# A change to a kernel

A Trainium2 kernel in Tile. Each change is traced through the code before it is run; then its result is given, and at the end why.

## The inputs

From the reference program:

~~~python
D_MODEL = 1024
BATCH = 1
SEQ = 1024
DEPTH = 1
CHUNK = 64
Q_BLOCK = 128
D_MIX = D_MODEL
MLA_HEADS = 4
MLA_NOPE = 128
MLA_ROPE = 64
MLA_V = 128
MLA_WIDTH = MLA_HEADS * MLA_V
Q_LORA = 384
KV_LORA = 256
ROPE_BASE = 10000.0
RWKV_HEAD = 64
RWKV_WIDTH = D_MIX - MLA_WIDTH
RWKV_HEADS = RWKV_WIDTH // RWKV_HEAD
DECAY_LORA = 64
AAA_LORA = 64
GATE_LORA = 128
MLA_COLS = Q_LORA + KV_LORA + MLA_ROPE
RWKV_COLS = 3 * RWKV_WIDTH + DECAY_LORA + AAA_LORA + GATE_LORA
IN_COLS = MLA_COLS + RWKV_COLS
D_FF = 2816
NORM_EPS = 1e-6
GN_EPS = 64e-5
N_MOD = 9
kernel_name = "hybrid_mla_rwkv7_macaron_adaln"
_first_inputs = setup_inputs
_narrow_inputs = setup_inputs
~~~

## The kernel

This version passes the check below. Parts that the changes do not touch are left out, as marked.

~~~python
import math
from contextlib import ExitStack
import numpy as np
import concourse.bacc as bacc
import concourse.bass as bass
import concourse.tile as tile
from concourse import bass_utils, mybir
from concourse._compat import with_exitstack
from concourse.masks import make_identity
F32 = mybir.dt.float32
F32R = mybir.dt.float32r
I32 = mybir.dt.int32
AF = mybir.ActivationFunctionType
ALU = mybir.AluOpType
AX = mybir.AxisListType
PSUM = bass.MemoryType.PSUM
DRAM = bass.MemoryType.DRAM
P = 128
D = 1024
S = 1024
HB = 512
ND = D // P
DFF = 2816
NF = DFF // P
GROUPS = (4, 4, 4, 4, 3, 3)
EPS = 1e-6
GN_EPS = 64e-5
QL = 384
KVL = 256
NH = 4
NJ = 4
L = 64
NCH = S // L
MLA_COLS = QL + KVL + 64
KAPPA = math.exp(-0.5)
SCALE = (128 + 64) ** -0.5
PV_ROWS = (
# ... lines 38 to 42 left out
class Ctx:
    pass
def split(k, src, hi, lo, eng="act"):
    if eng == "act":
        k.nc.scalar.copy(out=hi, in_=src)
    elif eng == "pool":
        k.nc.gpsimd.tensor_copy(out=hi, in_=src)
    else:
        k.nc.vector.tensor_copy(out=hi, in_=src)
    k.nc.vector.tensor_tensor(out=lo, in0=src, in1=hi.bitcast(F32), op=ALU.subtract)
def mm3(k, out, lh, ll, rh, rl, first, last):
    k.nc.tensor.matmul(out, lhsT=lh, rhs=rh, start=first, stop=False)
    k.nc.tensor.matmul(out, lhsT=lh, rhs=rl, start=False, stop=False)
    k.nc.tensor.matmul(out, lhsT=ll, rhs=rh, start=False, stop=last)
def banks(k, stack, **tags):
    assert sum(n for n, _ in tags.values()) == 8
    k.psum = stack.enter_context(k.tc.tile_pool(name="psum", bufs=1, space=PSUM, reuse_waits="tile"))
    k.bank = {name: (tag, n) for tag, (n, names) in tags.items() for name in names.split()}
def ps(k, name):
    tag, n = k.bank[name]
    return k.psum.tile([P, HB], F32, name="ps_" + name, tag=tag, bufs=n)
def conditioning(k, pool):
    nc = k.nc
    crow = pool.tile([ND, P], F32, name="crow", tag="draw", bufs=2)
    nc.sync.dma_start(out=crow, in_=k.I["c"][0].rearrange("(r p) -> r p", p=P))
    k.cact = k.const.tile([P, ND], F32, name="cact")
    t = ps(k, "rows")
    nc.tensor.transpose(t[:, :ND], crow, k.ident[:ND, :ND])
    nc.scalar.activation(out=k.cact, in_=t[:, :ND], func=AF.Silu)
def load_vectors(k, pool):
    nc = k.nc
    k.off = {}
    rows = pool.tile([96, P], F32, name="rows", tag="sg", bufs=2)
    nc.gpsimd.memset(rows, 0.0)
    at = 0
# ... lines 78 to 85 left out
    brow = pool.tile([72, P], F32, name="brow", tag="sg", bufs=2)
    nc.scalar.dma_start(out=brow, in_=k.I["b_mod"][0].rearrange("(r p) -> r p", p=P))
    return rows, brow
def turn_vectors(k, rows, brow):
    nc = k.nc
    k.pv = k.const.tile([P, 96], F32, name="pv")
    k.bmod = k.const.tile([P, 72], F32, name="bmod")
    t = ps(k, "rows")
    nc.tensor.transpose(t[:, :96], rows, k.ident[:96, :96])
    nc.vector.tensor_copy(out=k.pv, in_=t[:, :96])
    t = ps(k, "brow")
    nc.tensor.transpose(t[:, :72], brow, k.ident[:72, :72])
    nc.vector.tensor_copy(out=k.bmod, in_=t[:, :72])
def vec(k, name, n=None, first=0):
    n = dict(PV_ROWS)[name] if n is None else n
    at = k.off[name] + first
    return k.pv[:, at : at + n]
def mod_load(k, pool, v, kt, tags, b=None):
    rows = k.I["w_mod"][0, kt * P : (kt + 1) * P, v * D : (v + 1) * D]
    if tags:
        w = pool.tile([P, D], F32, name="wmod", tag=tags[kt % len(tags)], bufs=4)
    else:
        w = pool.tile([P, HB], F32, name="wmod", tag="wm", bufs=k.wm)
        rows = rows[:, b * HB : (b + 1) * HB]
    k.nc.sync.dma_start(out=w, in_=rows)
    return w
def mod_finish(k, v, then):
    m = k.mod[:, v, :]
    k.nc.vector.tensor_tensor(out=m, in0=m, in1=k.bmod[:, v * 8 : (v + 1) * 8], op=ALU.add)
    if then:
        then()
def mod_steps(k, pool, v, then=None, tags=None):
    nc = k.nc
    acc = []
    def load(kt, b):
        if not acc:
            t = pool.tile([P, D], F32, name="macc", tag="macc", bufs=1)
            acc.extend((t[:, :HB], t[:, HB:]))
        w = mod_load(k, pool, v, kt, tags, b)
        parts = ((acc[0], w[:, :HB]), (acc[1], w[:, HB:])) if tags else ((acc[b], w),)
        c = k.cact[:, kt : kt + 1]
        for s, x in parts:
            if kt == 0:
                nc.vector.tensor_scalar(out=s, in0=x, scalar1=c, scalar2=None, op0=ALU.mult)
            else:
                nc.vector.scalar_tensor_tensor(out=s, in0=x, scalar=c, in1=s, op0=ALU.mult, op1=ALU.add)
    def finish():
        for b in range(2):
            t = ps(k, "mod")
            for i in range(4):
                nc.tensor.transpose(t[:, i * P : (i + 1) * P], acc[b][:, i * P : (i + 1) * P], k.ident)
            nc.vector.tensor_reduce(
                out=k.mod[:, v, 4 * b : 4 * b + 4], in_=t.rearrange("p (a q) -> p a q", q=P), axis=AX.X, op=ALU.add
            )
        mod_finish(k, v, then)
# ... lines 141 to 159 left out
def gain(k, name, v):
    nc = k.nc
    nc.vector.scalar_tensor_tensor(
        out=k.gs[name], in0=k.mod[:, v, :], scalar=1.0, in1=vec(k, name), op0=ALU.add, op1=ALU.mult
    )
class SumSq:
    def __init__(self, k, pool, eng=None):
        self.k, self.pool, self.eng = k, pool, eng or k.nc.gpsimd
        self.acc = pool.tile([P, HB], F32, name="nacc", tag="nacc", bufs=1)
        self.first = True
    def add(self, h):
        nc = self.k.nc
        if self.first:
            nc.scalar.activation(out=self.acc, in_=h, func=AF.Square)
            self.first = False
        else:
            sq = self.pool.tile([P, HB], F32, name="nsq", tag="wm", bufs=self.k.wm)
            nc.scalar.activation(out=sq, in_=h, func=AF.Square)
            self.eng.tensor_tensor(out=self.acc, in0=self.acc, in1=sq, op=ALU.add)
def rstd(k, pool, ss):
    nc = k.nc
    t = ps(k, "norm")
    nc.tensor.matmul(t, lhsT=k.ones, rhs=ss.acc, start=True, stop=True)
    r = pool.tile([P, HB], F32, name="nr", tag="nr", bufs=1)
    nc.scalar.activation(out=r, in_=t, func=AF.Sqrt, scale=1.0 / D, bias=k.eps)
    nc.vector.reciprocal(out=r, in_=r)
    return r
def norm_mod(k, pool, r, h, half, name, sh, u):
    nc = k.nc
    for d in range(ND):
        t = pool.tile([P, HB], F32, name="nt", tag="wm", bufs=k.wm)
# ... lines 191 to 202 left out
def u_tiles(k, pool, halves=(0, 1)):
    out = [[None, None] for _ in range(ND)]
    for a in halves:
        for d in range(ND):
            out[d][a] = tuple(pool.tile([P, HB], F32R, name=f"u{d}_{a}{s}", tag=f"u{d}_{a}{s}") for s in "hl")
    return out
def h_tiles(k, pool):
    return [[pool.tile([P, HB], F32, name=f"h{d}_{a}", tag=f"h{d}_{a}") for a in range(2)] for d in range(ND)]
def load_x(k, pool, a):
    x = []
    for b in range(4):
        t0 = a * HB + b * P
        x.append([pool.tile([P, HB], F32, name="x", tag=("hh", "hl")[a], bufs=9) for _ in range(2)])
        for q in range(2):
            k.nc.sync.dma_start(out=x[b][q], in_=k.I["x"][0, t0 : t0 + P, q * HB : (q + 1) * HB])
    return x
def turn_x(k, x, h, a, ss):
    nc = k.nc
    for d in range(ND):
        t = ps(k, "x")
        for b in range(4):
            c = slice((d % 4) * P, (d % 4 + 1) * P)
            nc.tensor.transpose(t[:, b * P : (b + 1) * P], x[b][d // 4][:, c], k.ident)
        if d % 2:
            nc.scalar.copy(out=h[d][a], in_=t)
        else:
            nc.vector.tensor_copy(out=h[d][a], in_=t)
        ss.add(h[d][a])
def ffn(k, u, h, wg, wu, wd, gt, pool, final, done, background=(), first=None):
    nc = k.nc
    background = list(background)
    def weights(f):
        out = []
        for w in (wg, wu):
            raw = pool.tile([P, ND, P], F32, name="wraw", tag="wraw", bufs=2)
            nc.sync.dma_start(out=raw, in_=w[0, :, f * P : (f + 1) * P].rearrange("(a p) q -> p a q", p=P))
            hi = pool.tile([P, ND, P], F32R, name="wh", tag="wh", bufs=4)
            lo = pool.tile([P, ND, P], F32R, name="wl", tag="wl", bufs=4)
            split(k, raw, hi, lo)
            out.append((hi, lo))
        return out
    def up(f, a, w, hid):
        p2 = []
        for hi, lo in w:
            t = ps(k, "up")
            for d in range(ND):
                uh, ul = u[d][a]
                mm3(k, t, hi[:, d, :], lo[:, d, :], uh, ul, d == 0, d == ND - 1)
            p2.append(t)
        s = pool.tile([P, HB], F32, name="sg", tag="sg", bufs=2)
        nc.scalar.activation(out=s, in_=p2[0], func=AF.Silu)
        nc.vector.tensor_tensor(out=s, in0=s, in1=p2[1], op=ALU.mult)
        hh = pool.tile([P, HB], F32R, name="hh", tag="hh", bufs=9)
        hl = pool.tile([P, HB], F32R, name="hl", tag="hl", bufs=9)
        split(k, s, hh, hl)
        hid[f, a] = (hh, hl)
    def down(f0, n, hid, d, halves, last):
        raw = pool.tile([P, 4, P], F32, name="draw", tag="draw", bufs=2)
        src = wd[0, f0 * P : (f0 + n) * P, d * P : (d + 1) * P].rearrange("(a p) q -> p a q", p=P)
        nc.sync.dma_start(out=raw[:, :n, :], in_=src)
        hi = pool.tile([P, 4, P], F32R, name="dh", tag="dh", bufs=2)
        lo = pool.tile([P, 4, P], F32R, name="dl", tag="dl", bufs=2)
# ... lines 265 to 303 left out
def half_gate(k, v):
    k.nc.vector.tensor_scalar(out=k.mod[:, v, :], in0=k.mod[:, v, :], scalar1=0.5, scalar2=None, op0=ALU.mult)
def store_out(k, pool, ss, h, half, gb):
# ... lines 307 to 311 left out
    r = pool.tile([P, 4], F32, name="fr", tag="fr", bufs=2)
    nc.scalar.activation(out=r, in_=t[:, :4], func=AF.Sqrt, scale=1.0 / D, bias=k.eps)
    nc.vector.reciprocal(out=r, in_=r)
    for b in range(4):
        for q in range(2):
# ... lines 317 to 319 left out
            o = pool.tile([P, HB], F32, name="o", tag="wm", bufs=k.wm)
# ... lines 321 to 326 left out
MAGIC = 12582912.0
NP2 = NCH // 2
HL = L // 2
def pieces(v, bits, n):
    out = []
    for _ in range(n - 1):
        q = 2.0 ** (math.floor(math.log2(v)) - bits + 1)
        p = math.floor(v / q) * q
        out.append(p)
        v -= p
    return out + [float(np.float32(v))]
def trig(k, pool, a):
    nc = k.nc
    tl = lambda name: pool.tile([P, HB], F32, name=name, tag="wm", bufs=k.wm)
    pi = pool.tile([P, HB], I32, name="pi", tag="wm", bufs=k.wm)
    nc.sync.dma_start(out=pi, in_=k.I["positions"][0:1, a * HB : (a + 1) * HB].broadcast_to([P, HB]))
    r = pool.tile([P, HB], F32, name="tr_r", tag="nr", bufs=1)
# ... lines 344 to 360 left out
def scratch(k, pool):
    d = lambda name, *shape: [pool.tile([P, *shape], F32, name=f"{name}{a}") for a in range(2)]
    k.hD = d("hD", ND, HB)
    k.sinD = d("sinD", HB)
    k.cosD = d("cosD", HB)
    k.arD = d("arD", NJ, 8, P)
    k.bkD = d("bkD", NJ, 8, P)
    k.m3D = [pool.tile([P, 8, 2, L], F32, name=f"m3D{c}") for c in range(NCH)]
    k.akD = [pool.tile([P, 8, L], F32, name=f"akD{p}") for p in range(NP2)]
    k.vD = d("vD", NJ, HB)
    k.boD = d("boD", NJ, HB)
    k.lgD = d("lgD", NJ, HB)
    k.xD = [pool.tile([8 * 8, L, L], F32, name=f"xD{g}") for g in range(2)]
    k.tD = [pool.tile([8 * 8, HL, HL], F32, name=f"tD{g}") for g in range(2)]
    k.fD = [pool.tile([8 * 8, L, L], F32, name=f"fD{g}") for g in range(2)]
def win_weights(k, pool, cols):
    nc = k.nc
    raw = pool.tile([P, ND, P], F32, name="wraw", tag="wraw", bufs=2)
    at = 0
    for c0, n in cols:
        nc.sync.dma_start(
            out=raw[:, :, at : at + n], in_=k.I["w_in"][0, :, c0 : c0 + n].rearrange("(a p) q -> p a q", p=P)
        )
        at += n
    hi = pool.tile([P, ND, P], F32R, name="wh", tag="wh", bufs=2)
    lo = pool.tile([P, ND, P], F32R, name="wl", tag="wl", bufs=2)
    split(k, raw, hi, lo)
    return hi, lo
def win_mm(k, w, u, a):
    t = ps(k, "in")
    for d in range(ND):
        uh, ul = u[d][a]
        mm3(k, t, w[0][:, d, :], w[1][:, d, :], uh, ul, d == 0, d == ND - 1)
    return t
def shifted(k, pool, t, a, halo, mix, out):
    nc = k.nc
    raw = pool.tile([P, HB + 1], F32, name="raw", tag="raw", bufs=4)
    if a == 0:
        nc.gpsimd.memset(raw[:, 0:1], 0.0)
    else:
        nc.gpsimd.tensor_copy(out=raw[:, 0:1], in_=halo[:, HB : HB + 1])
    nc.scalar.copy(out=raw[:, 1:], in_=t)
    nc.gpsimd.tensor_tensor(out=out, in0=raw[:, :HB], in1=raw[:, 1:], op=ALU.subtract)
    nc.vector.scalar_tensor_tensor(out=out, in0=out, scalar=mix, in1=raw[:, 1:], op0=ALU.mult, op1=ALU.add)
    return raw
def win_rwkv(k, u, pool, wpool):
    nc = k.nc
    C0 = MLA_COLS
    mix = lambda i: vec(k, "rwkv_shift_mix")[:, i : i + 1]
    k.ka1 = pool.tile([P, NJ], F32, name="ka1")
    nc.vector.tensor_scalar(out=k.ka1, in0=vec(k, "rwkv_k_a"), scalar1=-1.0, scalar2=1.0, op0=ALU.mult, op1=ALU.add)
    lw = pool.tile([P, HB], F32, name="lw", tag="lw", bufs=1)
    nc.sync.dma_start(out=lw[0:64, :], in_=k.I["rwkv_w2"][0])
    nc.sync.dma_start(out=lw[64:128, :], in_=k.I["rwkv_a2"][0])
    lwh = pool.tile([P, HB], F32R, name="lwh", tag="lwh", bufs=1)
    lwl = pool.tile([P, HB], F32R, name="lwl", tag="lwl", bufs=1)
    split(k, lw, lwh, lwl)
    g2 = pool.tile([P, HB], F32, name="lw", tag="lw", bufs=1)
    nc.sync.dma_start(out=g2, in_=k.I["rwkv_g2"][0])
    k.g2 = [pool.tile([P, HB], F32R, name=f"g2{s}", tag=f"g2{s}", bufs=1) for s in range(2)]
    split(k, g2, *k.g2)
    xwa, sg = [], []
    w = [win_weights(k, wpool, [(C0 + 1536 + P * i, P)]) for i in range(2)]
    raw = [None, None]
    for a in range(2):
        for i, (name, got) in enumerate((("xwa", xwa), ("sg", sg))):
            t = win_mm(k, w[i], u, a)
            x = pool.tile([P, HB], F32, name="x_", tag="x_", bufs=2)
            raw[i] = shifted(k, pool, t, a, raw[i], mix(12 + i), x)
            if i == 0:
                nc.scalar.activation(out=x[0:64, :], in_=x[0:64, :], func=AF.Tanh)
            else:
                nc.scalar.activation(out=x, in_=x, func=AF.Sigmoid)
            pair = tuple(pool.tile([P, HB], F32R, name=f"{name}{s}{a}", tag=f"{name}{s}{a}", bufs=1) for s in "hl")
            split(k, x, *pair)
            got.append(pair)
    rest = []
    for j in range(NJ):
        kvr = []
        for i, name in ((1, "k"), (2, "v"), (0, "r")):
            w = win_weights(k, wpool, [(C0 + 512 * i + P * j, P)])
            raw = None
            both = []
            if rest and i:
                rest.pop(0)()
            for a in range(2):
                t = win_mm(k, w, u, a)
                x = pool.tile([P, HB], F32, name=f"{name}s", tag=f"{name}s", bufs=4)
                raw = shifted(k, pool, t, a, raw, mix(4 * i + j), x)
                both.append(x)
            kvr.append(both)
        for a in range(2):
            rest.append(prep(k, pool, j, a, kvr[0][a], kvr[1][a], kvr[2][a], xwa[a], sg[a], (lwh, lwl)))
    for r in rest:
        r()
def prep(k, pool, j, a, kx, vx, rx, xwa, sg, lw):
    nc = k.nc
    tl = lambda name, bufs=1: pool.tile([P, HB], F32, name=name, tag=name, bufs=bufs)
    c1 = lambda name: vec(k, name)[:, j : j + 1]
    cols = slice(j * P, (j + 1) * P)
    c3 = lambda x: x.rearrange("p (c t) -> p c t", t=L)
    def lora(rows):
        t = ps(k, "lora")
        mm3(k, t, lw[0][rows, cols], lw[1][rows, cols], xwa[0][rows, :], xwa[1][rows, :], True, True)
        return t
# ... lines 466 to 469 left out
    E = pool.tile([P, 8, L + 1], F32, name="E", tag="E", bufs=1)
# ... lines 471 to 478 left out
    kk = tl("kk")
    nc.scalar.activation(out=kk, in_=kx, func=AF.Square, scale=c1("rwkv_k_k"))
    t = ps(k, "kk")
# ... lines 482 to 487 left out
    AR = pool.tile([P, 4, 4, L], F32, name="AR", tag="AR", bufs=2)
    BK = pool.tile([P, 4, 4, L], F32, name="BK", tag="BK", bufs=2)
    c4 = lambda x: x.rearrange("p (c s t) -> p c s t", s=2, t=L)
# ... lines 491 to 503 left out
        t = ps(k, "bo")
        nc.tensor.matmul(t, lhsT=k.bd, rhs=kx, start=True, stop=True)
        bo = tl("bo")
# ... lines 507 to 516 left out
def rope(k, pool, t, a, out):
    nc = k.nc
    sw = pool.tile([P, HB], F32, name="rsw", tag="msq", bufs=2)
    nc.vector.tensor_tensor(out=out, in0=t, in1=k.cos[a], op=ALU.mult)
    for q in range(4):
        s = q ^ 1
        nc.vector.tensor_tensor(
            out=sw[32 * q : 32 * q + 32, :], in0=t[32 * s : 32 * s + 32, :], in1=k.sin[a][32 * s : 32 * s + 32, :], op=ALU.mult
        )
    nc.gpsimd.tensor_tensor(out=out, in0=out, in1=sw, op=ALU.add)
def mla_in(k, u, pool, wpool):
    nc = k.nc
    k.cos, k.sin = [], []
    for a in range(2):
        for dst, src, n in ((k.cos, k.cosD, "cos"), (k.sin, k.sinD, "sin")):
            x = pool.tile([P, HB], F32, name=f"{n}{a}")
            nc.sync.dma_start(out=x, in_=src[a])
            dst.append(x)
    k.rstd = {}
    k.lat = {}
    k.vr = pool.tile([P, 8], F32, name="vr")
    for name, c0, n, gname in (("q", 0, 3, "q_norm_g"), ("kv", QL, 2, "kv_norm_g")):
        acc = [pool.tile([P, HB], F32, name=f"acc{a}", tag=f"acc{a}") for a in range(2)]
        for i in range(n):
            w = win_weights(k, wpool, [(c0 + P * i, P)])
            g = vec(k, gname)[:, i : i + 1]
            for a in range(2):
                t = win_mm(k, w, u, a)
                hi = pool.tile([P, HB], F32R, name=f"{name}h{i}_{a}")
                lo = pool.tile([P, HB], F32R, name=f"{name}l{i}_{a}")
                nc.scalar.mul(out=hi, in_=t, mul=g)
                nc.vector.scalar_tensor_tensor(
                    out=lo, in0=t, scalar=g, in1=hi.bitcast(F32), op0=ALU.mult, op1=ALU.subtract
                )
                k.lat[name, i, a] = (hi, lo)
                if i == 0:
                    nc.scalar.activation(out=acc[a], in_=t, func=AF.Square)
                else:
                    sq = pool.tile([P, HB], F32, name="msq", tag="msq", bufs=2)
                    nc.scalar.activation(out=sq, in_=t, func=AF.Square)
                    nc.vector.tensor_tensor(out=acc[a], in0=acc[a], in1=sq, op=ALU.add)
        for a in range(2):
            t = ps(k, "mn")
            nc.tensor.matmul(t, lhsT=k.ones, rhs=acc[a], start=True, stop=True)
            r = pool.tile([P, HB], F32, name=f"rstd_{name}{a}")
            nc.scalar.activation(out=r, in_=t, func=AF.Sqrt, scale=1.0 / (n * P), bias=k.eps)
            nc.vector.reciprocal(out=r, in_=r)
            k.rstd[name, a] = r
        if name == "kv":
            t = ps(k, "vr")
            for b in range(8):
                nc.tensor.matmul(
                    t[:, b : b + 1], lhsT=acc[b // 4][:, (b % 4) * P : (b % 4 + 1) * P], rhs=k.ones[:, 0:1], start=True, stop=True
                )
            nc.scalar.activation(out=k.vr, in_=t[:, :8], func=AF.Sqrt, scale=1.0 / KVL, bias=k.eps)
            nc.vector.reciprocal(out=k.vr, in_=k.vr)
    w = win_weights(k, wpool, [(QL + KVL, 64), (QL + KVL, 64)])
    k.krot = []
    for a in range(2):
        t = win_mm(k, w, u, a)
        x = pool.tile([P, HB], F32, name=f"krot{a}")
        rope(k, pool, t, a, x)
        k.krot.append(x)
def lat_weights(k, pool, src, n, parts):
    nc = k.nc
    width = sum(x[1] for x in parts)
    assert n * width <= HB
    raw = pool.tile([P, HB], F32, name="uraw", tag="uraw", bufs=2)
    hi = pool.tile([P, HB], F32R, name="uh", tag="uh", bufs=2)
    lo = pool.tile([P, HB], F32R, name="ul", tag="ul", bufs=2)
    v = lambda x: x[:, : n * width].rearrange("p (a q) -> p a q", q=width)
    at = 0
    for c0, m in parts:
        nc.sync.dma_start(out=v(raw)[:, :, at : at + m], in_=src[0, :, c0 : c0 + m].rearrange("(a p) q -> p a q", p=P))
        at += m
    split(k, raw[:, : n * width], hi[:, : n * width], lo[:, : n * width])
    return v(hi), v(lo)
def mla_up(k, pool, wpool, att):
    nc = k.nc
    k.q, k.kn, k.kr, k.v = ({} for _ in range(4))
    for a in (1, 0):
        k.q[a] = att.tile([P, NH + 2, HB], F32, name=f"q{a}")
        for s in range(2):
            for h in range(NH):
                k.kn[h, s, a] = att.tile([P, HB], F32R, name=f"kn{h}_{s}{a}")
            k.kr[s, a] = att.tile([P, HB], F32R, name=f"kr_{s}{a}")
        for b in range(4 * a, 4 * a + 4):
            k.v[b] = att.tile([P, HB], F32, name=f"v{b}")
    def up(w, name, n, a, c):
        t = ps(k, "uq")
        for i in range(n):
            hi, lo = k.lat[name, i, a]
            mm3(k, t, w[0][:, i, c : c + P], w[1][:, i, c : c + P], hi, lo, i == 0, i == n - 1)
        return t
    for h in range(NH):
        w = lat_weights(k, wpool, k.I["w_uq"], 3, [(h * 192, P)])
        for a in range(2):
            t = up(w, "q", 3, a, 0)
            nc.vector.tensor_tensor(out=k.q[a][:, h], in0=t, in1=k.rstd["q", a], op=ALU.mult)
    for h in range(2):
        w = lat_weights(k, wpool, k.I["w_uq"], 3, [(2 * h * 192 + P, 64), ((2 * h + 1) * 192 + P, 64)])
        for a in range(2):
            t = up(w, "q", 3, a, 0)
            x = k.q[a][:, NH + h]
            rope(k, pool, t, a, x)
            nc.gpsimd.tensor_tensor(out=x, in0=x, in1=k.rstd["q", a], op=ALU.mult)
    for h in range(NH):
        w = lat_weights(k, wpool, k.I["w_ukv"], 2, [(h * 256, P)])
        for a in range(2):
            t = up(w, "kv", 2, a, 0)
            x = pool.tile([P, HB], F32, name="ktmp", tag="msq", bufs=2)
            nc.vector.tensor_tensor(out=x, in0=t, in1=k.rstd["kv", a], op=ALU.mult)
            split(k, x, k.kn[h, 0, a], k.kn[h, 1, a])
    for q in range(2):
        w = lat_weights(k, wpool, k.I["w_ukv"], 2, [(h * 256 + P, P) for h in (2 * q, 2 * q + 1)])
        for b in range(8):
            t = ps(k, "v")[:, :256]
            for i in range(2):
                hi, lo = k.lat["kv", i, b // 4]
                c = slice((b % 4) * P, (b % 4 + 1) * P)
                mm3(k, t, hi[:, c], lo[:, c], w[0][:, i, :], w[1][:, i, :], i == 0, i == 1)
            nc.scalar.mul(out=k.v[b][:, 256 * q : 256 * q + 256], in_=t, mul=k.vr[:, b : b + 1])
    for a in range(2):
        split(k, k.krot[a], k.kr[0, a], k.kr[1, a])
def attention(k, pool, i):
    nc = k.nc
    a, c = i // 4, slice((i % 4) * P, (i % 4 + 1) * P)
    qh = pool.tile([P, NH + 2, P], F32R, name="qh", tag="qh", bufs=2)
    ql = pool.tile([P, NH + 2, P], F32R, name="ql", tag="ql", bufs=2)
# ... lines 646 to 650 left out
    inv = pool.tile([P, NH], F32, name="inv", tag="inv", bufs=2)
    po = ps(k, "ov")
    o = k.o[i]
    for h in range(NH):
        st = pool.tile([P, 8], F32, name="st", tag="st", bufs=4)
# ... lines 656 to 669 left out
        pr = pool.tile([P, S], F32, name="pr", tag="pr", bufs=2)
# ... lines 671 to 677 left out
        pt = pool.tile([P, S], F32, name="pt", tag="pt", bufs=2)
        for x, (t, s0, m) in enumerate(sc):
            tp = ps(k, "pt")
# ... lines 681 to 695 left out
    st = pool.tile([P, 8], F32, name="st", tag="st", bufs=4)
    sq = pool.tile([P, HB], F32, name="osq", tag="osq", bufs=1)
# ... lines 698 to 701 left out
def attn_out(k, o, a, y):
    nc = k.nc
    for d in range(NH):
        t = ps(k, "ya")
        for b in range(4):
            nc.tensor.transpose(t[:, b * P : (b + 1) * P], o[4 * a + b][:, d * P : (d + 1) * P], k.ident)
        g = vec(k, "attn_out_norm_g")[:, d : d + 1]
        hi, lo = y[d][a]
        nc.scalar.mul(out=hi, in_=t, mul=g)
        nc.vector.scalar_tensor_tensor(out=lo, in0=t, scalar=g, in1=hi.bitcast(F32), op0=ALU.mult, op1=ALU.subtract)
def rows_of(e):
    return (slice(64, 128), slice(0, 64)) if e == 0 else (slice(0, 64), slice(64, 128))
def half_rows(hh):
    return slice(64 * hh, 64 * hh + 64)
h8 = lambda t: t.rearrange("p (h q) -> p h q", q=L)
def decays(k, pool):
    k.wl = pool.tile([P, 8, NP2], F32, name="wl_")
    for e in range(2):
        for hh in range(2):
            k.nc.gpsimd.tensor_copy(out=k.wl[half_rows(e), hh::2, :], in_=k.WL[half_rows(hh), :, e::2])
def inverse_tools(k, pool):
    nc = k.nc
    k.pad = pool.tile([P, NJ, 2, 2, P], F32, name="pad")
    k.T64 = pool.tile([P, HL, L], F32, name="T64")
    k.T11, k.T22 = (pool.tile([P, 8, 2, HL], F32, name=n) for n in ("T11", "T22"))
    k.w1 = pool.tile([P, 8, HL], F32, name="w1")
    for t in (k.pad, k.T64, k.T11, k.T22, k.w1):
        nc.gpsimd.memset(t, 0.0)
    k.X = {}
def cross(k, pool, p):
    nc = k.nc
    a, c = p // 4, slice((2 * p) % 8, (2 * p) % 8 + 2)
    two = lambda x: x.rearrange("p j c q -> p j (c q)")
    for hh in range(2):
        r = half_rows(hh)
        nc.sync.dma_start(out=two(k.pad[r, :, hh]), in_=two(k.arD[a][r, :, c]))
    bk = pool.tile([P, NJ, 2, P], F32, name="bk", tag="bk", bufs=2)
    nc.sync.dma_start(out=two(bk), in_=two(k.bkD[a][:, :, c]))
    x = k.X[p] = pool.tile([P, 8, L], F32, name="X", tag="X", bufs=6)
    ak = pool.tile([P, 8, L], F32, name="ak", tag="ak", bufs=2)
    ms = []
    for e in range(2):
        u, v = rows_of(e)
        m3 = pool.tile([P, 8, 2, L], F32, name="m3", tag="m3", bufs=2)
        for q in range(2):
            t = ps(k, "x")
            hs = slice(4 * q, 4 * q + 4)
            for j in range(2):
                nc.tensor.matmul(
                    t[:, j * 256 : (j + 1) * 256].rearrange("p (h q) -> p h q", q=P),
                    lhsT=bk[:, 2 * q + j, e, :], rhs=k.pad[:, 2 * q + j, :, e, :], start=True, stop=True,
                )
            t4 = t.rearrange("p (h s q) -> p h s q", s=2, q=L)
            m = lambda r, i: k.wmask[r, None, i * L : (i + 1) * L].broadcast_to([P if r == slice(0, P) else 64, 4, L])
            nc.vector.tensor_tensor(out=x[u, hs], in0=t4[u, :, 1 - e], in1=m(u, 0), op=ALU.mult)
            nc.vector.tensor_tensor(out=ak[v, hs], in0=t4[v, :, 1 - e], in1=m(v, 0), op=ALU.mult)
            nc.vector.tensor_tensor(out=m3[:, hs, e], in0=t4[:, :, e], in1=m(slice(0, P), 1), op=ALU.mult)
        ci = 2 * (p % 4) + e
        nc.sync.dma_start(out=k.xD[p // 4][8 * ci : 8 * ci + 8].rearrange("h s t -> s h t"), in_=x[u])
        ms.append(m3)
    nc.sync.dma_start(out=k.akD[p], in_=ak)
    w = k.WL[:, :, 2 * p : 2 * p + 2][:, :, :, None].broadcast_to([P, NJ, 2, P])
    nc.gpsimd.tensor_tensor(out=bk, in0=bk, in1=w, op=ALU.mult)
    for e in range(2):
        t = ps(k, "x")
        for j in range(NJ):
            nc.tensor.transpose(t[:, j * P : (j + 1) * P], bk[:, j, e, :], k.ident)
        nc.scalar.copy(out=ms[e][:, :, 1 - e], in_=h8(t))
        nc.sync.dma_start(out=k.m3D[2 * p + e], in_=ms[e])
def inverse32(k, pool, g):
    nc = k.nc
    xp = pool.tile([P, HL, HL], F32, name="xp", tag="xp", bufs=1)
# ... lines 774 to 776 left out
    T = pool.tile([P, HL, HL], F32, name="T32", tag="T32", bufs=1)
    pr = pool.tile([P, HL * HL], F32, name="Tpr", tag="Tpr", bufs=1)
# ... lines 779 to 788 left out
    for b in range(2):
        s = slice(HL * b, HL * b + HL)
        r = slice(64 * b, 64 * b + 64)
        nc.vector.tensor_copy(out=k.T64[r, :, s], in_=T[r].rearrange("p a b -> p b a"))
        nc.sync.dma_start(out=k.fD[g][:, s, :], in_=k.T64[r])
def inverse(k, pool, p):
    nc = k.nc
    g = p // 4
    x = k.X.pop(p)
    low = lambda e: slice(64 - 64 * e, 96 - 64 * e)
    high = lambda e: slice(96 - 64 * e, 128 - 64 * e)
    at = lambda e: slice(8 * (2 * (p % 4) + e), 8 * (2 * (p % 4) + e) + 8)
    for e in range(2):
        nc.sync.dma_start(out=k.T11[low(e), :, e], in_=k.tD[g][at(e)].rearrange("h t c -> t h c"))
        nc.sync.dma_start(out=k.T22[high(e), :, e], in_=k.fD[g][at(e), HL:, HL:].rearrange("h t c -> t h c"))
    def products(rows, lhs, rhs):
        t = ps(k, "t")[:, : 8 * HL].rearrange("p (h q) -> p h q", q=HL)
        for e in range(2):
            for h in range(8):
                nc.tensor.matmul(t[rows(e), h], lhsT=lhs[:, h], rhs=rhs[:, h, e], start=True, stop=True)
        return t
    t = products(high, x[:, :, HL:], k.T11)
    for e in range(2):
        nc.scalar.copy(out=k.w1[high(e)], in_=t[high(e)])
    t = products(low, k.w1, k.T22)
    y = pool.tile([P, 8, HL], F32, name="T12", tag="T12", bufs=1)
    for e in range(2):
        nc.vector.tensor_copy(out=y[low(e)], in_=t[low(e)])
        nc.sync.dma_start(out=k.fD[g][at(e), :HL, HL:].rearrange("h t c -> t h c"), in_=y[low(e)])
def chain_tools(k, pool):
    k.m1 = [[pool.tile([P, 8, 2, L], F32, name=f"m1{i}{e}") for e in range(2)] for i in range(3)]
    k.TF = [pool.tile([P, 8, P], F32, name=f"TF{i}") for i in range(3)]
    k.Z = [pool.tile([P, 8, L], F32, name=f"Z{e}") for e in range(2)]
    for e in range(2):
        for m in k.m1:
            k.nc.gpsimd.memset(m[e][rows_of(e)[0], :, e], 0.0)
        k.nc.gpsimd.memset(k.Z[e], 0.0)
    for t in k.TF:
        k.nc.gpsimd.memset(t, 0.0)
class Pair:
    def __init__(self, k, pool, p):
        nc = k.nc
        self.k, self.p = k, p
        a, c0 = p // 4, (2 * p) % 8
        new = lambda n: [pool.tile([P, 8, L], F32, name=n, tag=n, bufs=6) for _ in range(2)]
        self.vx = pool.tile([P, NJ, P], F32, name="vx", tag="vx", bufs=3)
# ... lines 835 to 845 left out
        self.m3 = [pool.tile([P, 8, 2, L], F32, name="m3", tag="m3", bufs=6) for _ in range(2)]
# ... lines 847 to 849 left out
    def values(self):
        nc = self.k.nc
        t = ps(self.k, "tm")
        for j in range(NJ):
            nc.tensor.transpose(t[:, j * P : (j + 1) * P], self.vx[:, j, :], self.k.ident)
        for e in range(2):
            u, v = rows_of(e)
            nc.scalar.copy(out=self.sv[e][u], in_=h8(t)[v])
            nc.scalar.copy(out=self.uv[e][v], in_=h8(t)[v])
def chain(k, pool, o, nxt, fill):
# ... lines 860 to 863 left out
    hs = [slice(4 * q, 4 * q + 4) for q in range(2)]
    for e in range(2):
        u, v = rows_of(e)
        m1, m3, sv, uv, Z = o.m1[e], o.m3[e], o.sv[e], o.uv[e], k.Z[e]
        after = o.sv[1] if e == 0 else (nxt.sv[0] if nxt else None)
# ... lines 869 to 874 left out
        if after is not None:
            sw = pool.tile([P, 8, L], F32, name="sw", tag="sw", bufs=2)
# ... lines 877 to 898 left out
    st = pool.tile([P, 4, 8], F32, name="gst", tag="gst", bufs=2)
# ... lines 900 to 902 left out
    yc = pool.tile([P, HB], F32, name="yc", tag="yc", bufs=2)
    nc.vector.tensor_tensor(out=h8(yc), in0=yp, in1=bc(st[:, 0]), op=ALU.subtract)
    a, c = p // 4, slice((p % 4) * P, (p % 4 + 1) * P)
    lg = pool.tile([P, NJ, P], F32, name="lgx", tag="lgx", bufs=2)
    nc.sync.dma_start(out=lg, in_=k.lgD[a][:, :, c])
    bo = pool.tile([P, NJ, P], F32, name="box", tag="box", bufs=2)
    nc.sync.dma_start(out=bo, in_=k.boD[a][:, :, c])
    def norm():
        sq = pool.tile([P, HB], F32, name="ysq", tag="ysq", bufs=1)
        nc.scalar.activation(out=sq, in_=yc, func=AF.Square)
        nc.vector.tensor_reduce(out=st[:, 1], in_=h8(sq), axis=AX.X, op=ALU.add)
        nc.scalar.activation(out=st[:, 2], in_=st[:, 1], func=AF.Sqrt, scale=1.0 / L, bias=k.gneps)
        nc.vector.reciprocal(out=st[:, 3], in_=st[:, 2])
        nc.gpsimd.tensor_tensor(out=h8(yc), in0=h8(yc), in1=bc(st[:, 3]), op=ALU.mult)
    def gate():
        t = ps(k, "yt")
        for j in range(NJ):
            nc.tensor.transpose(t[:, j * P : (j + 1) * P], yc[:, j * P : (j + 1) * P], k.ident)
        y = k.yb[a][:, :, c]
        nc.vector.tensor_tensor(out=y, in0=t.rearrange("p (j q) -> p j q", q=P), in1=lg, op=ALU.mult)
        nc.gpsimd.tensor_tensor(out=y, in0=y, in1=bo, op=ALU.add)
    return norm, gate
def out_proj(k, pool, upool, o, h, final, done):
    nc = k.nc
    ys = []
    for a in range(2):
        y = u_tiles(k, upool, (a,))
        attn_out(k, o, a, y)
        for j in range(NJ):
            split(k, k.yb[a][:, j, :], *y[NH + j][a])
        ys.append(y)
    for a in range(2):
        for d in range(ND):
            nc.sync.dma_start(out=h[d][a], in_=k.hD[a][:, d, :])
            raw = pool.tile([P, ND, P], F32, name="wo", tag="wo", bufs=2)
            nc.sync.dma_start(out=raw, in_=k.I["w_out"][0, :, d * P : (d + 1) * P].rearrange("(a p) q -> p a q", p=P))
            hi = pool.tile([P, ND, P], F32R, name="woh", tag="woh", bufs=2)
            lo = pool.tile([P, ND, P], F32R, name="wol", tag="wol", bufs=2)
            split(k, raw, hi, lo)
            t = ps(k, "wo")
            for q in range(ND):
                mm3(k, t, hi[:, q, :], lo[:, q, :], *ys[a][q][a], q == 0, q == ND - 1)
            nc.vector.scalar_tensor_tensor(
                out=h[d][a], in0=t, scalar=k.mod[:, 5, d : d + 1], in1=h[d][a], op0=ALU.mult, op1=ALU.add
            )
            final(a, d)
        done(a)
def consts():
    c = np.zeros((P, 2 + P), np.float32)
    p = np.arange(P)
    c[:, 0] = np.tile((10000.0 ** (-np.arange(32) / 32)).astype(np.float32), 4)
# ... lines 954 to 962 left out
def setup(ctx, k, tc, I, out):
# ... lines 964 to 967 left out
    k.const = ctx.enter_context(tc.tile_pool(name="const", bufs=1, side="left"))
    k.dram = ctx.enter_context(tc.tile_pool(name="dram", bufs=1, space=DRAM))
    ct = lambda name, *shape, dt=F32: k.const.tile([P, *shape], dt, name=name)
    k.ident = ct("ident", P)
# ... lines 972 to 974 left out
    for name, value in (("eps", EPS), ("gneps", GN_EPS), ("halfpi", math.pi / 2)):
        setattr(k, name, ct(name, 1))
        nc.gpsimd.memset(getattr(k, name), value)
    k.bd = ct("bd", P)
    nc.gpsimd.memset(k.bd, 0.0)
    nc.gpsimd.memset(k.bd[0:64, 0:64], 1.0)
    nc.gpsimd.memset(k.bd[64:128, 64:128], 1.0)
    k.reset = ct("reset", HB)
    nc.gpsimd.memset(k.reset, 1.0)
    nc.gpsimd.memset(k.reset[:, ::L], 0.0)
    k.cst = ct("cst", 2 + P)
    nc.scalar.dma_start(out=k.cst, in_=I["cst"])
    k.wmask = k.cst[:, 2:]
    k.lmask = ct("lmask", 2, 2, 16, dt=I32)
    nc.scalar.dma_start(out=k.lmask, in_=I["msk"])
    k.mod = ct("mod", 9, ND)
    k.WL = ct("WL", NJ, NCH)
    k.gs = {n: ct("gs_" + n, ND) for n in ("ffn1_norm_g", "mix_norm_g", "ffn2_norm_g")}
    scratch(k, k.dram)
class Normed:
    def __init__(self, k, pool, upool, h, name, sh, then=None):
        self.k, self.pool, self.upool, self.h, self.name, self.sh, self.then = k, pool, upool, h, name, sh, then
        self.u = [[None, None] for _ in range(ND)]
        self.ss = [None, None]
    def final(self, a, d):
        if self.ss[a] is None:
            self.ss[a] = SumSq(self.k, self.pool)
        self.ss[a].add(self.h[d][a])
    def done(self, a):
        for d, pair in enumerate(u_tiles(self.k, self.upool, (a,))):
            self.u[d][a] = pair[a]
        norm_mod(self.k, self.pool, rstd(self.k, self.pool, self.ss[a]), self.h, a, self.name, self.sh, self.u)
        if self.then:
            self.then(a)
@with_exitstack
def tile_layer(ctx, tc, I, out):
# ... lines 1011 to 1013 left out
    pool_ = lambda name, side="right": tc.tile_pool(name=name, bufs=1, side=side, reuse_waits="tile")
    es_p = ExitStack()
    banks(k, es_p, up=(4, "x up rows brow mrow"), dn=(2, "dn"), side=(2, "mod norm"))
    es_u = ExitStack()
    upool = es_u.enter_context(pool_("u1", "left"))
    with pool_("h1") as hp:
        h = h_tiles(k, hp)
        with pool_("ffn1") as pool:
# ... lines 1022 to 1034 left out
            mod_products(k, pool, 0, ("wh", "wl"), pool.tile([1, D], F32, name="mrow", tag="macc", bufs=1))
            norm_mod(k, pool, r, h, 0, "ffn1_norm_g", 0, u)
            x1 = []
            def other():
                ss = SumSq(k, pool, nc.vector)
                turn_x(k, x1, h, 1, ss)
                norm_mod(k, pool, rstd(k, pool, ss), h, 1, "ffn1_norm_g", 0, u)
# ... lines 1042 to 1046 left out
            def spill(a):
                for d in range(ND):
                    nc.sync.dma_start(out=k.hD[a][:, d, :], in_=h[d][a])
            n2 = Normed(k, pool, upool, h, "mix_norm_g", 3, spill)
            ffn(
                k, u, h, I["ffn1_w_gate"], I["ffn1_w_up"], I["ffn1_w_down"], k.mod[:, 2, :], pool,
                n2.final, n2.done, back, (lambda: x1.extend(load_x(k, pool, 1)), other),
            )
    es_p.close()
    banks(k, es_p, main=(4, "in uq v"), lora=(2, "lora g"), red=(2, "kk bo mn vr"))
    with pool_("winw", "left") as wpool:
        with pool_("prep") as pool:
            win_rwkv(k, n2.u, pool, wpool)
        es_o = ExitStack()
        op = es_o.enter_context(pool_("heads"))
        k.o = [op.tile([P, HB], F32, name=f"o{i}") for i in range(8)]
        es_q = ExitStack()
        qkv = es_q.enter_context(pool_("qkv"))
        mla_in(k, n2.u, qkv, wpool)
    es_u.close()
    with pool_("att", "left") as att:
        with pool_("upw") as pool:
            mla_up(k, qkv, pool, att)
        es_q.close()
        es_p.close()
        banks(k, es_p, s=(3, "s"), pt=(2, "pt"), ov=(1, "ov"), x=(1, "x"), t=(1, "t"))
        with pool_("inv") as ip, pool_("attn") as pool:
            decays(k, op)
            inverse_tools(k, ip)
            steps = "c0 c1 c2 c3 i0 a7 c4 c5 c6 c7 i1 a6 v0 v1 v2 v3 a5 a4 v4 v5 v6 v7 a3 a2 a1 a0"
            for step in steps.split():
                n = int(step[1])
                if step[0] == "a":
                    attention(k, pool, n)
                else:
                    {"c": cross, "i": inverse32, "v": inverse}[step[0]](k, ip, n)
    es_p.close()
    banks(k, es_p, z=(3, "z"), st=(2, "st"), y=(1, "y"), tm=(1, "tm"), yt=(1, "yt"))
    op = es_o.enter_context(pool_("yb"))
    k.yb = [op.tile([P, NJ, HB], F32, name=f"yb{a}") for a in range(2)]
    with pool_("chain", "left") as pool:
        chain_tools(k, pool)
        ops = [Pair(k, pool, p) for p in range(2)]
# ... lines 1090 to 1097 left out
            def fill():
                if steps:
                    steps.pop(0)()
# ... lines 1101 to 1103 left out
        for step in tail:
            step()
    es_p.close()
    banks(k, ctx, up=(4, "wo up"), dn=(2, "dn"), side=(2, "ya norm fin o"))
    upool = ctx.enter_context(pool_("u3", "left"))
    h = h_tiles(k, ctx.enter_context(pool_("h2", "left")))
    with pool_("wout") as pool:
        k.wm = 4
        n3 = Normed(k, pool, upool, h, "ffn2_norm_g", 6)
        out_proj(k, pool, upool, k.o, h, n3.final, n3.done)
    es_o.close()
    with pool_("ffn2") as pool:
        k.wm = 3
        gb = pool.tile([P, D], F32, name="gb")
        nc.sync.dma_start(out=gb, in_=I["final_norm_g"][None, :].broadcast_to([P, D]))
        sums = [None, None]
        def final(a, d):
            if sums[a] is None:
                sums[a] = SumSq(k, pool)
            sums[a].add(h[d][a])
# ... lines 1124 to 1127 left out
def kernel(**inputs):
    arrays = {n: np.asarray(v) for n, v in inputs.items()}
    arrays["cst"], arrays["msk"] = consts()
    nc = bacc.Bacc("TRN2", target_bir_lowering=False, num_devices=1)
    I = {
        n: nc.dram_tensor(n, a.shape, mybir.dt.from_np(a.dtype), kind="ExternalInput").ap() for n, a in arrays.items()
    }
    out = nc.dram_tensor("out", (1, S, D), F32, kind="ExternalOutput").ap()
    with tile.TileContext(nc) as tc:
        tile_layer(tc, I, out)
    r = bass_utils.run_bass_kernel_spmd(nc, [arrays], core_ids=[0])
    return r.results[0]["out"]
~~~

## The check

Each version is built for the chip and then run in the instruction-level simulator with its race detector on. The run must end, and the outputs must be finite and agree with the reference within bounds. A version can fail by a data race, a semaphore race, a deadlock, NaN or inf, wrong values, a read of memory that it has not written, or a refusal by the build. The simulator fills memory that was never written with NaN and refuses most reads of bytes that still belong to an earlier tile. Tile gives a tile its slot at its first write; tiles of one tag take their slots in the order in which the code first writes them, while other ready work may be reordered; a deadlock over slots is found when the kernel is built.

## Change 1, to the kernel above

~~~diff
--- before.py
+++ after.py
@@ -368,6 +368,7 @@
     k.m3D = [pool.tile([P, 8, 2, L], F32, name=f"m3D{c}") for c in range(NCH)]
     k.akD = [pool.tile([P, 8, L], F32, name=f"akD{p}") for p in range(NP2)]
     k.vD = d("vD", NJ, HB)
+    k.oD = [pool.tile([P, HB], F32, name=f"oD{i}") for i in range(8)]
     k.boD = d("boD", NJ, HB)
     k.lgD = d("lgD", NJ, HB)
     k.xD = [pool.tile([8 * 8, L, L], F32, name=f"xD{g}") for g in range(2)]
@@ -407,6 +408,9 @@
     nc = k.nc
     C0 = MLA_COLS
     mix = lambda i: vec(k, "rwkv_shift_mix")[:, i : i + 1]
+    k.reset = pool.tile([P, HB], F32, name="reset")
+    nc.gpsimd.memset(k.reset, 1.0)
+    nc.gpsimd.memset(k.reset[:, ::L], 0.0)
     k.ka1 = pool.tile([P, NJ], F32, name="ka1")
     nc.vector.tensor_scalar(out=k.ka1, in0=vec(k, "rwkv_k_a"), scalar1=-1.0, scalar2=1.0, op0=ALU.mult, op1=ALU.add)
     lw = pool.tile([P, HB], F32, name="lw", tag="lw", bufs=1)
@@ -524,7 +528,7 @@
             out=sw[32 * q : 32 * q + 32, :], in0=t[32 * s : 32 * s + 32, :], in1=k.sin[a][32 * s : 32 * s + 32, :], op=ALU.mult
         )
     nc.gpsimd.tensor_tensor(out=out, in0=out, in1=sw, op=ALU.add)
-def mla_in(k, u, pool, wpool):
+def mla_in(k, u, pool, wpool, between):
     nc = k.nc
     k.cos, k.sin = [], []
     for a in range(2):
@@ -539,6 +543,7 @@
         acc = [pool.tile([P, HB], F32, name=f"acc{a}", tag=f"acc{a}") for a in range(2)]
         for i in range(n):
             w = win_weights(k, wpool, [(c0 + P * i, P)])
+            between()
             g = vec(k, gname)[:, i : i + 1]
             for a in range(2):
                 t = win_mm(k, w, u, a)
@@ -591,7 +596,7 @@
         at += m
     split(k, raw[:, : n * width], hi[:, : n * width], lo[:, : n * width])
     return v(hi), v(lo)
-def mla_up(k, pool, wpool, att):
+def mla_up(k, pool, wpool, att, between):
     nc = k.nc
     k.q, k.kn, k.kr, k.v = ({} for _ in range(4))
     for a in (1, 0):
@@ -610,6 +615,7 @@
         return t
     for h in range(NH):
         w = lat_weights(k, wpool, k.I["w_uq"], 3, [(h * 192, P)])
+        between()
         for a in range(2):
             t = up(w, "q", 3, a, 0)
             nc.vector.tensor_tensor(out=k.q[a][:, h], in0=t, in1=k.rstd["q", a], op=ALU.mult)
@@ -650,7 +656,7 @@
     segs = [(s, min(HB, n - s)) for s in range(0, n, HB)]
     inv = pool.tile([P, NH], F32, name="inv", tag="inv", bufs=2)
     po = ps(k, "ov")
-    o = k.o[i]
+    o = pool.tile([P, HB], F32, name="o", tag="o", bufs=2)
     for h in range(NH):
         st = pool.tile([P, 8], F32, name="st", tag="st", bufs=4)
         sc = []
@@ -699,12 +705,16 @@
     nc.scalar.activation(out=st[:, 1:2], in_=st[:, 0:1], func=AF.Sqrt, scale=1.0 / HB, bias=k.eps)
     nc.vector.reciprocal(out=st[:, 2:3], in_=st[:, 1:2])
     nc.gpsimd.tensor_scalar(out=o, in0=o, scalar1=st[:, 2:3], scalar2=None, op0=ALU.mult)
-def attn_out(k, o, a, y):
-    nc = k.nc
+    nc.sync.dma_start(out=k.oD[i], in_=o)
+def attn_out(k, pool, a, y):
+    nc = k.nc
+    o = [pool.tile([P, HB], F32, name="oin", tag="oin", bufs=4) for _ in range(4)]
+    for b in range(4):
+        nc.sync.dma_start(out=o[b], in_=k.oD[4 * a + b])
     for d in range(NH):
         t = ps(k, "ya")
         for b in range(4):
-            nc.tensor.transpose(t[:, b * P : (b + 1) * P], o[4 * a + b][:, d * P : (d + 1) * P], k.ident)
+            nc.tensor.transpose(t[:, b * P : (b + 1) * P], o[b][:, d * P : (d + 1) * P], k.ident)
         g = vec(k, "attn_out_norm_g")[:, d : d + 1]
         hi, lo = y[d][a]
         nc.scalar.mul(out=hi, in_=t, mul=g)
@@ -714,20 +724,21 @@
 def half_rows(hh):
     return slice(64 * hh, 64 * hh + 64)
 h8 = lambda t: t.rearrange("p (h q) -> p h q", q=L)
-def decays(k, pool):
-    k.wl = pool.tile([P, 8, NP2], F32, name="wl_")
+def decays(k):
+    k.wl = k.const.tile([P, 8, NP2], F32, name="wl")
     for e in range(2):
         for hh in range(2):
             k.nc.gpsimd.tensor_copy(out=k.wl[half_rows(e), hh::2, :], in_=k.WL[half_rows(hh), :, e::2])
+def cross_tools(k, pool):
+    k.pad = pool.tile([P, NJ, 2, 2, P], F32, name="pad")
+    k.nc.gpsimd.memset(k.pad, 0.0)
 def inverse_tools(k, pool):
     nc = k.nc
-    k.pad = pool.tile([P, NJ, 2, 2, P], F32, name="pad")
     k.T64 = pool.tile([P, HL, L], F32, name="T64")
     k.T11, k.T22 = (pool.tile([P, 8, 2, HL], F32, name=n) for n in ("T11", "T22"))
     k.w1 = pool.tile([P, 8, HL], F32, name="w1")
-    for t in (k.pad, k.T64, k.T11, k.T22, k.w1):
+    for t in (k.T64, k.T11, k.T22, k.w1):
         nc.gpsimd.memset(t, 0.0)
-    k.X = {}
 def cross(k, pool, p):
     nc = k.nc
     a, c = p // 4, slice((2 * p) % 8, (2 * p) % 8 + 2)
@@ -735,14 +746,13 @@
     for hh in range(2):
         r = half_rows(hh)
         nc.sync.dma_start(out=two(k.pad[r, :, hh]), in_=two(k.arD[a][r, :, c]))
-    bk = pool.tile([P, NJ, 2, P], F32, name="bk", tag="bk", bufs=2)
+    bk = pool.tile([P, NJ, 2, P], F32, name="bk", tag="bk", bufs=1)
     nc.sync.dma_start(out=two(bk), in_=two(k.bkD[a][:, :, c]))
-    x = k.X[p] = pool.tile([P, 8, L], F32, name="X", tag="X", bufs=6)
-    ak = pool.tile([P, 8, L], F32, name="ak", tag="ak", bufs=2)
     ms = []
     for e in range(2):
         u, v = rows_of(e)
         m3 = pool.tile([P, 8, 2, L], F32, name="m3", tag="m3", bufs=2)
+        xa = pool.tile([P, 8, L], F32, name="xa", tag="xa", bufs=2)
         for q in range(2):
             t = ps(k, "x")
             hs = slice(4 * q, 4 * q + 4)
@@ -752,14 +762,13 @@
                     lhsT=bk[:, 2 * q + j, e, :], rhs=k.pad[:, 2 * q + j, :, e, :], start=True, stop=True,
                 )
             t4 = t.rearrange("p (h s q) -> p h s q", s=2, q=L)
-            m = lambda r, i: k.wmask[r, None, i * L : (i + 1) * L].broadcast_to([P if r == slice(0, P) else 64, 4, L])
-            nc.vector.tensor_tensor(out=x[u, hs], in0=t4[u, :, 1 - e], in1=m(u, 0), op=ALU.mult)
-            nc.vector.tensor_tensor(out=ak[v, hs], in0=t4[v, :, 1 - e], in1=m(v, 0), op=ALU.mult)
-            nc.vector.tensor_tensor(out=m3[:, hs, e], in0=t4[:, :, e], in1=m(slice(0, P), 1), op=ALU.mult)
+            m = lambda i: k.wmask[:, None, i * L : (i + 1) * L].broadcast_to([P, 4, L])
+            nc.vector.tensor_tensor(out=xa[:, hs], in0=t4[:, :, 1 - e], in1=m(0), op=ALU.mult)
+            nc.vector.tensor_tensor(out=m3[:, hs, e], in0=t4[:, :, e], in1=m(1), op=ALU.mult)
         ci = 2 * (p % 4) + e
-        nc.sync.dma_start(out=k.xD[p // 4][8 * ci : 8 * ci + 8].rearrange("h s t -> s h t"), in_=x[u])
+        nc.sync.dma_start(out=k.xD[p // 4][8 * ci : 8 * ci + 8].rearrange("h s t -> s h t"), in_=xa[u])
+        nc.sync.dma_start(out=k.akD[p][v], in_=xa[v])
         ms.append(m3)
-    nc.sync.dma_start(out=k.akD[p], in_=ak)
     w = k.WL[:, :, 2 * p : 2 * p + 2][:, :, :, None].broadcast_to([P, NJ, 2, P])
     nc.gpsimd.tensor_tensor(out=bk, in0=bk, in1=w, op=ALU.mult)
     for e in range(2):
@@ -794,11 +803,14 @@
 def inverse(k, pool, p):
     nc = k.nc
     g = p // 4
-    x = k.X.pop(p)
+    x = pool.tile([P, 8, HL], F32, name="x21", tag="x21", bufs=1)
     low = lambda e: slice(64 - 64 * e, 96 - 64 * e)
     high = lambda e: slice(96 - 64 * e, 128 - 64 * e)
     at = lambda e: slice(8 * (2 * (p % 4) + e), 8 * (2 * (p % 4) + e) + 8)
+    if p == 0:
+        nc.gpsimd.memset(x, 0.0)
     for e in range(2):
+        nc.sync.dma_start(out=x[low(e)], in_=k.xD[g][at(e), :HL, HL:].rearrange("h s t -> s h t"))
         nc.sync.dma_start(out=k.T11[low(e), :, e], in_=k.tD[g][at(e)].rearrange("h t c -> t h c"))
         nc.sync.dma_start(out=k.T22[high(e), :, e], in_=k.fD[g][at(e), HL:, HL:].rearrange("h t c -> t h c"))
     def products(rows, lhs, rhs):
@@ -807,7 +819,7 @@
             for h in range(8):
                 nc.tensor.matmul(t[rows(e), h], lhsT=lhs[:, h], rhs=rhs[:, h, e], start=True, stop=True)
         return t
-    t = products(high, x[:, :, HL:], k.T11)
+    t = products(high, x, k.T11)
     for e in range(2):
         nc.scalar.copy(out=k.w1[high(e)], in_=t[high(e)])
     t = products(low, k.w1, k.T22)
@@ -922,12 +934,12 @@
         nc.vector.tensor_tensor(out=y, in0=t.rearrange("p (j q) -> p j q", q=P), in1=lg, op=ALU.mult)
         nc.gpsimd.tensor_tensor(out=y, in0=y, in1=bo, op=ALU.add)
     return norm, gate
-def out_proj(k, pool, upool, o, h, final, done):
+def out_proj(k, pool, upool, h, final, done):
     nc = k.nc
     ys = []
     for a in range(2):
         y = u_tiles(k, upool, (a,))
-        attn_out(k, o, a, y)
+        attn_out(k, pool, a, y)
         for j in range(NJ):
             split(k, k.yb[a][:, j, :], *y[NH + j][a])
         ys.append(y)
@@ -979,9 +991,6 @@
     nc.gpsimd.memset(k.bd, 0.0)
     nc.gpsimd.memset(k.bd[0:64, 0:64], 1.0)
     nc.gpsimd.memset(k.bd[64:128, 64:128], 1.0)
-    k.reset = ct("reset", HB)
-    nc.gpsimd.memset(k.reset, 1.0)
-    nc.gpsimd.memset(k.reset[:, ::L], 0.0)
     k.cst = ct("cst", 2 + P)
     nc.scalar.dma_start(out=k.cst, in_=I["cst"])
     k.wmask = k.cst[:, 2:]
@@ -1053,35 +1062,32 @@
                 n2.final, n2.done, back, (lambda: x1.extend(load_x(k, pool, 1)), other),
             )
     es_p.close()
-    banks(k, es_p, main=(4, "in uq v"), lora=(2, "lora g"), red=(2, "kk bo mn vr"))
+    banks(k, es_p, main=(4, "in uq v"), lora=(2, "lora g x"), red=(2, "kk bo mn vr"))
     with pool_("winw", "left") as wpool:
         with pool_("prep") as pool:
             win_rwkv(k, n2.u, pool, wpool)
-        es_o = ExitStack()
-        op = es_o.enter_context(pool_("heads"))
-        k.o = [op.tile([P, HB], F32, name=f"o{i}") for i in range(8)]
         es_q = ExitStack()
+        xp = es_q.enter_context(pool_("cross"))
+        cross_tools(k, xp)
+        decays(k)
+        crosses = [lambda p=p: cross(k, xp, p) for p in range(NP2)]
+        between = lambda: crosses.pop(0)() if crosses else None
         qkv = es_q.enter_context(pool_("qkv"))
-        mla_in(k, n2.u, qkv, wpool)
+        mla_in(k, n2.u, qkv, wpool, between)
     es_u.close()
     with pool_("att", "left") as att:
         with pool_("upw") as pool:
-            mla_up(k, qkv, pool, att)
+            mla_up(k, qkv, pool, att, between)
         es_q.close()
         es_p.close()
-        banks(k, es_p, s=(3, "s"), pt=(2, "pt"), ov=(1, "ov"), x=(1, "x"), t=(1, "t"))
+        banks(k, es_p, s=(4, "s"), pt=(2, "pt"), ov=(1, "ov"), t=(1, "t"))
         with pool_("inv") as ip, pool_("attn") as pool:
-            decays(k, op)
             inverse_tools(k, ip)
-            steps = "c0 c1 c2 c3 i0 a7 c4 c5 c6 c7 i1 a6 v0 v1 v2 v3 a5 a4 v4 v5 v6 v7 a3 a2 a1 a0"
-            for step in steps.split():
-                n = int(step[1])
-                if step[0] == "a":
-                    attention(k, pool, n)
-                else:
-                    {"c": cross, "i": inverse32, "v": inverse}[step[0]](k, ip, n)
+            for step in "i0 a7 i1 v0 v1 v2 v3 a6 v4 v5 v6 v7 a5 a4 a3 a2 a1 a0".split():
+                {"a": attention, "i": inverse32, "v": inverse}[step[0]](k, pool if step[0] == "a" else ip, int(step[1]))
     es_p.close()
     banks(k, es_p, z=(3, "z"), st=(2, "st"), y=(1, "y"), tm=(1, "tm"), yt=(1, "yt"))
+    es_o = ExitStack()
     op = es_o.enter_context(pool_("yb"))
     k.yb = [op.tile([P, NJ, HB], F32, name=f"yb{a}") for a in range(2)]
     with pool_("chain", "left") as pool:
@@ -1110,7 +1116,7 @@
     with pool_("wout") as pool:
         k.wm = 4
         n3 = Normed(k, pool, upool, h, "ffn2_norm_g", 6)
-        out_proj(k, pool, upool, k.o, h, n3.final, n3.done)
+        out_proj(k, pool, upool, h, n3.final, n3.done)
     es_o.close()
     with pool_("ffn2") as pool:
         k.wm = 3
~~~

### Trace

1. Hunks in order.
- `scratch`: eight DRAM tiles `k.oD[i]`, [128, 512].
- `win_rwkv`: `k.reset` moves from `const` to the `prep` pool; `setup` drops it.
- `mla_in`, `mla_up`: `between()` after each weight load.
- `attention`: `o` becomes tag "o", bufs 2, stored to `k.oD[i]`.
- `attn_out`: four "oin" tiles, bufs 4, loaded from `k.oD[4*a+b]`.
- `decays`: `k.wl` moves to `const`. `cross_tools` takes `k.pad`; `k.X` goes.
- `cross`: "bk" bufs 1; `x` and `ak` merge into "xa" (bufs 2); `akD[p][v]` stored per `e`.
- `inverse`: `x` is a new tile of tag "x21", bufs 1, [128, 8, 32], `memset` only `if p == 0`, loaded from `xD` on `low(e)`.
- `out_proj`: drops `o`.
- `tile_layer`: PSUM name "x" joins tag `lora` (2 banks); `s` gets 4 banks; pool "cross"; new step order; `es_o` opened later.

2. Are all crosses run? `NP2` = 16 // 2 = 8. `mla_in` calls `between()` 3 times for "q" and 2 for "kv": p = 0..4. `mla_up` calls it for h = 0..3: p = 5, 6, 7, then the list is empty and `None` returns. All eight are traced before `es_q.close()`, so `xp` is still open. `arD`, `bkD`, `WL` come from `prep`, whose writing lines are left out; `win_rwkv` ends with `for r in rest: r()` before any cross is traced.

3. Banks. 4+2+2 = 8 and 4+2+1+1 = 8, so the assert holds. `ps(k, "x")` resolves to tag `lora` while that `banks` call is live, through `mla_up`. After the rebank only `attention`, `inverse32`, `inverse` run; the printed `inverse` asks for "t". Each cross uses 4 + 2 "x" tiles, each read by VectorE or ScalarE right after its matmuls; no reader waits on a later "x" tile, so two slots rotate.

4. Slots in `cross`. "m3": both tiles of one p are live until the final `dma_start(out=k.m3D[2*p+e])`; bufs 2 holds exactly both. "xa": e = 0 and e = 1 take two slots, each released by its two DMAs. "bk" with bufs 1: the load for p+1 waits for the transposes of p, which need the GpSimd multiply, "x" banks and nothing of p+1. On TensorE the cross matmuls sit between `win_weights` and `win_mm`; the "wh"/"wl" tiles have bufs 2 and their readers follow without depending on a later cross. No cycle appears.

5. Values of `xa`. Old: `x[u]` and `ak[v]` each from `t4[·, :, 1-e]` times mask column block 0 on the same rows. New: one instruction over all 128 partitions, same operands. For q = 0, 1 `hs` covers 0:4 and 4:8, so `xa` is fully written before the DMAs. e = 0 has v = 0:64, e = 1 has v = 64:128, so `akD[p]` is filled as before. The instruction has one PSUM input and one SBUF input, which is legal.

6. `k.reset` and `k.wl`. The reader of `k.reset` lies in left-out lines; the three lines now precede every `prep` call in the same pool. `k.wl` reads `k.WL` after `win_rwkv` and lives in `const`, so its later readers find it. `e`, `hh` in 0..1 cover all partitions and all eight columns.

7. Path of `o`. Attention i writes `o` (lines left out), scales it, then stores to `oD[i]`; all eight steps a7..a0 appear in the new string. `attn_out` with a = 0 loads `oD[0..3]` into four slots; for d = 0..3 the transposes read all four; a = 1 reuses the slots once those transposes finish, and these need only "ya" banks and the `u` tiles of half 0. Tile orders the DRAM tiles. This path is sound.

8. What does `products(high, x, k.T11)` read? `lhsT=lhs[:, h]` is `x[:, h]`: all 128 partitions, 32 columns, for h = 0..7. In the old code this was `X[p][:, :, 32:]`, written on u = 64:128 (e = 0) and u = 0:64 (e = 1), so every partition was written under that tile.

9. What writes the new `x`? `low(0)` = 64:96, `low(1)` = 0:32. The DMAs fill those 64 partitions only. Source `xD[g][at(e), :32, 32:]` is s = 0..31, t = 32..63; the old `x[u]` put s = 0 at partition 64 for e = 0 and at 0 for e = 1, so the data matches. Partitions 32:64 and 96:128 get no DMA.

10. Trips by hand. v0 (p = 0): `memset(x, 0.0)` writes all 128 partitions, then the DMAs; the matmul reads written bytes only. v1 (p = 1): `pool.tile(... tag="x21", bufs=1)` is a new tile; `if p == 0` is false; the DMAs write 64:96 and 0:32; the first matmul, e = 0, h = 0, reads `x[:, 0]` including 32:64 and 96:128. With one slot those bytes hold the zeros that p = 0's tile wrote. They still belong to that earlier tile, and the simulator refuses such a read. v4 and v7 repeat the pattern. Arithmetically the result would be right, since `k.T11` is zero off `low(e)` and the old bytes are zero, but `k.T11` is one persistent tile from `inverse_tools`, while `x` is renewed at each call. No printed line writes the missing partitions for p ≥ 1.

11. New step order. "i0 a7 i1 v0…": `inverse32(g)` reads `xD[g]`, complete since all crosses are earlier; v0..v3 follow i0, v4..v7 follow i1. `k.T64` is shared by i0 and i1, with its DMA to `fD[g]` ordered by Tile. The middle of `inverse32` is left out.

12. Space. The right side loses "heads" (8 × 2 KiB = 16 KiB) and gains "cross": pad 4×2×2×128×4 = 8 KiB, bk 4 KiB, m3 2 × 4 KiB, xa 2 × 2 KiB = 24 KiB; `const` loses 2 KiB and gains 256 B. Net growth during `mla_in` is about 6 KiB. Rough total there per partition: `u1` 32 × 2 = 64 KiB; `winw` 3 tags × 2 × 4 = 24 KiB; `qkv` cos/sin 8, latents 40, acc 4, msq 4, rstd 8, krot 4 = 68 KiB; cross 24; sum 180 KiB plus a few KiB of constants, below the roughly 208 KiB usable that the Trainium skill's "SBUF — State Buffer" states. During `mla_up`: `att` q 24, kn 32, kr 8, v 16 = 80, `upw` 12, qkv 68, cross 24 = 184 KiB. In "wout", "oin" adds 8 KiB while 16 KiB of heads vanish. Pool order on the right: "cross" opens, "qkv" opens, `es_q.close()` releases them in reverse. No refusal follows from the printed sizes.

13. Weighing. The build is expected to succeed: banks sum to 8, slots rotate, space fits by the printed figures. The crosses, `oD` and `akD` paths close. The fault of step 10 is certain on every schedule: at v1 the matmul's `lhsT` reads partitions 32:64 and 96:128 of a fresh "x21" tile that only the previous tile wrote. A space refusal from left-out lines is merely possible. The forecast is a refused read of another tile's bytes.

Verdict before the run: it reads memory that it has not written, or goes out of bounds (chance of passing: 4 in 100).

### Result

The version read memory that it had not written, or went out of bounds.

~~~text
RuntimeError: Attempt to read data for sbuf tensor x21_8817 (id: 1173) accessed memory that's potentially conflicting with
  - x21_8768 (line 806, id: 1171)
~~~

## Trying a fix

Steps 8 to 10 found it: `x21_8817` is the x21 tile of a later `inverse` call, and `x21_8768`, made at line 806, is an earlier one, whose zeros still hold partitions 32:64 and 96:128. One persistent zeroed tile, like `k.T11`, supplies them at every call.

~~~diff
--- before.py
+++ after.py
@@ -738,5 +738,6 @@
     k.T11, k.T22 = (pool.tile([P, 8, 2, HL], F32, name=n) for n in ("T11", "T22"))
     k.w1 = pool.tile([P, 8, HL], F32, name="w1")
-    for t in (k.T64, k.T11, k.T22, k.w1):
+    k.x21 = pool.tile([P, 8, HL], F32, name="x21")
+    for t in (k.T64, k.T11, k.T22, k.w1, k.x21):
         nc.gpsimd.memset(t, 0.0)
 def cross(k, pool, p):
@@ -804,10 +805,8 @@
     nc = k.nc
     g = p // 4
-    x = pool.tile([P, 8, HL], F32, name="x21", tag="x21", bufs=1)
+    x = k.x21
     low = lambda e: slice(64 - 64 * e, 96 - 64 * e)
     high = lambda e: slice(96 - 64 * e, 128 - 64 * e)
     at = lambda e: slice(8 * (2 * (p % 4) + e), 8 * (2 * (p % 4) + e) + 8)
-    if p == 0:
-        nc.gpsimd.memset(x, 0.0)
     for e in range(2):
         nc.sync.dma_start(out=x[low(e)], in_=k.xD[g][at(e), :HL, HL:].rearrange("h s t -> s h t"))
~~~

All 128 partitions of `k.x21` are zeroed once, each call reloads only `low(e)`, and Tile orders those loads after the previous call's matmuls. The zero blocks of `k.T11` cancel the other half's rows. Space stays at one 1 KiB slot and "T12", "xa" and `k.w1` read only written bytes. The remaining risk is a later fault in the `oD` path, the out-projection or the chain, which the stopped run had not reached. Chance of passing: 88 in 100.

The patched version passed the check.

The run confirms that zeros in the tile being read end the refusal, and that the rest of the change passes in the simulator; the patched version was not run on a chip. The padding now has an owner for all eight calls. By the code the zeros were already in the slot, so the patch settles who owns the bytes and not which values the matmul reads. It gives up no overlap, since `bufs=1` allowed one tile anyway. The forecast's "had not reached" is too broad for the `oD` path: `a7`, with its store, precedes `v0` in the code.

## Why change 1 failed

The deciding rule comes from the check's statement: bytes that an earlier tile wrote still belong to it until the new tile writes them, and a new tile of the same tag does not inherit them.

In the earlier passing kernel the same matmul read `k.X[p]`, which `cross` wrote on `u` = 64:128 and 0:64, so on every partition.

By the code a chip would likely compute the right values even from the failing version: the single slot keeps its zeros, and `k.T11` is zero off `low(e)`. This was not run on a chip; only the checker is shown to object.

The trace in hindsight. Steps 8 and 10 decided it, and both hold. Step 1 is wrong where it puts `between()` after each weight load: `mla_in` has none after its last `win_weights`, and `mla_up` has one only in its first loop; step 2 counts the calls rightly. Steps 2 and 6 rested on left-out lines of `prep` for the writers of `arD`, `bkD`, `WL` and the reader of `k.reset`; step 7 on left-out lines of `attention`, step 11 on the middle of `inverse32`; step 12 guessed the size of the constants. The first result settles the space doubt, since the version was built and ran. The patched version keeps those parts unchanged and passes, so they hold in the simulator. The trace named no second fault, and none showed.

To carry over. When a change allocates a tagged tile on every call and zeroes it only on the first, compare the bytes that the later calls write with those that any instruction reads from the tile, here the matmul's `lhsT`. In the simulator, zero padding that a matmul reads must either be written in every new tile or live in a tile that is allocated once.
